# A change to a kernel

A Trainium2 kernel in raw Bass. Each change is traced through the code before it is run; then its result is given, and at the end why.

## The inputs

From the reference program:

~~~python
D_MODEL = 2048
BATCH = 1
SEQ = 256
DEPTH = 2
N_EVEN = (DEPTH + 1) // 2
N_ODD = DEPTH // 2
EPS = 1e-6
DA_WIDTH = D_MODEL // 2
DA_HEADS = 8
DA_HEAD_DIM = DA_WIDTH // DA_HEADS // 2
DA_V_DIM = 2 * DA_HEAD_DIM
ROPE_DIM = DA_HEAD_DIM // 4
ROPE_THETA = 500000.0
Q_BLOCK = 128
RW_WIDTH = D_MODEL // 2
RW_HEAD = 64
RW_HEADS = RW_WIDTH // RW_HEAD
DECAY_LORA = 64
AAA_LORA = 64
GATE_LORA = 32
RW_IN = 3 * RW_WIDTH + DECAY_LORA + AAA_LORA + GATE_LORA
RW_GN_EPS = 64e-5
EVEN_IN = 3 * DA_WIDTH + RW_IN
EVEN_OUT = DA_WIDTH + RW_WIDTH
HG_EXPAND = 128
HG_HEADS = D_MODEL // HG_EXPAND
HG_HEAD_DIM = D_MODEL // HG_HEADS
HG_CHUNK = 64
ODD_IN = 4 * D_MODEL
FFN_HIDDEN = -(-8 * D_MODEL // (3 * 256)) * 256
kernel_name = "hybrid_diffattn_rwkv7_hgrn2_swiglu"
_drawn_inputs = setup_inputs
def setup_inputs(seed: int = 0) -> dict:
    key = jax.random.key(seed)
    ks = iter(list(jax.random.split(key, 32)))
    nrm = lambda shape, scale: jax.random.normal(next(ks), shape, jnp.float32) * scale
    gain = lambda shape: 1.0 + nrm(shape, 0.02)
    D = D_MODEL
    return {
        "x": nrm((BATCH, SEQ, D), 1.0),
        "attn_norm_g": gain((DEPTH, D)),
        "ffn_norm_g": gain((DEPTH, D)),
        "final_norm_g": gain((D,)),
        "even_w_in": nrm((N_EVEN, D, EVEN_IN), D ** -0.5),
        "even_w_out": nrm((N_EVEN, EVEN_OUT, D), EVEN_OUT ** -0.5),
        "da_lambda": nrm((N_EVEN, 4, DA_HEAD_DIM), 0.1),
        "da_subln_g": gain((N_EVEN, DA_V_DIM)),
        "rw_mu": jax.random.uniform(next(ks), (N_EVEN, RW_IN), jnp.float32),
        "rw_w0": jax.random.uniform(next(ks), (N_EVEN, RW_WIDTH), jnp.float32, minval=-6.5, maxval=-1.5),
        "rw_w_up": nrm((N_EVEN, DECAY_LORA, RW_WIDTH), 0.1 * DECAY_LORA ** -0.5),
        "rw_a0": nrm((N_EVEN, RW_WIDTH), 0.1),
        "rw_a_up": nrm((N_EVEN, AAA_LORA, RW_WIDTH), 0.5 * AAA_LORA ** -0.5),
        "rw_g_up": nrm((N_EVEN, GATE_LORA, RW_WIDTH), GATE_LORA ** -0.5),
        "rw_k_k": 0.85 + nrm((N_EVEN, RW_WIDTH), 0.02),
        "rw_k_a": gain((N_EVEN, RW_WIDTH)),
        "rw_r_k": nrm((N_EVEN, RW_HEADS, RW_HEAD), 0.1),
        "rw_ln_w": gain((N_EVEN, RW_WIDTH)),
        "rw_ln_b": nrm((N_EVEN, RW_WIDTH), 0.01),
        "odd_w_in": nrm((N_ODD, D, ODD_IN), D ** -0.5),
        "odd_w_out": nrm((N_ODD, D, D), D ** -0.5),
        "hg_lower_bound": nrm((DEPTH, D), 1.0),
        "hg_norm_g": gain((N_ODD, HG_HEAD_DIM)),
        "ffn_w_gate": nrm((DEPTH, D, FFN_HIDDEN), D ** -0.5),
        "ffn_w_up": nrm((DEPTH, D, FFN_HIDDEN), D ** -0.5),
        "ffn_w_down": nrm((DEPTH, FFN_HIDDEN, D), FFN_HIDDEN ** -0.5),
    }
def setup_inputs(seed=0):
    import zlib
    import numpy as np
    out = dict(_drawn_inputs(seed))
    spreads = {}
    factors = {'ffn_norm_g': 2.744,
     'final_norm_g': 2.94,
     'da_subln_g': 3.776,
     'rw_w_up': 8.0,
     'rw_a0': 2.874,
     'rw_k_k': 7.378,
     'rw_k_a': 5.749,
     'rw_ln_w': 6.233,
     'rw_ln_b': 8.0,
     'hg_norm_g': 7.559}
    for name, (base, spread) in spreads.items():
        noise = np.random.default_rng([zlib.crc32(name.encode()), seed]).standard_normal(out[name].shape)
        drawn = base * np.exp(spread * noise) if base else spread * noise
        out[name] = __import__('jax').numpy.asarray(drawn.astype(out[name].dtype))
    for name, factor in factors.items():
        out[name] = (out[name] * factor).astype(out[name].dtype)
    return out
~~~

## The kernel

This version passes the check below. Parts that the changes do not touch are left out, as marked.

~~~python
from contextlib import ExitStack
import math
import numpy as np
import concourse.bass as bass
from concourse import mybir
F32 = mybir.dt.float32
F32R = mybir.dt.float32r
ACT = mybir.ActivationFunctionType
ALU = mybir.AluOpType
AX = mybir.AxisListType
P = 128
D = 2048
T = 256
KT = D // P
NRW = 8
NHG = 16
FB = 44
# ... lines 18 to 21 left out
HALF = KT // 2
LEVELS = 7
LAM_INIT = 0.8 - 0.6 * math.exp(0.0)
NEG_EXP_HALF = -math.exp(-0.5)
LOG_SHIFT = 24
C_ONES, C_HEAD, C_ROT = 0, 128, 256
# ... lines 28 to 38 stand in the diff
G_LB0, G_LB1 = 80, 96
G_SUB, G_HGN, G_MUW, G_MUG = 112, 113, 114, 115
G_LAM = 116
NG = G_LAM + 256
def shape_constants():
    c = np.zeros((P, C_END), np.float32)
    i = np.arange(P)
    c[:, C_ID:C_ID + P] = np.eye(P)
# ... lines 47 to 52 left out
    s, t = i[:, None], i[None, :]
    for l in range(LEVELS):
# ... lines 55 to 62 stand in the diff
    ang = (np.arange(T, dtype=np.float32)[None, :] * inv[:, None]).astype(np.float32)
    c[:, C_COS:C_COS + T] = 1.0
    for comp in range(2):
        for half in range(2):
            r = 64 * comp + 8 * half
            c[r:r + 8, C_COS:C_COS + T] = np.cos(ang)
            c[r:r + 8, C_SIN:C_SIN + T] = np.sin(ang)
    low = np.where(i[None, :] <= i[:, None], 0.0, -1e30)
    c[:, C_CAUSAL:C_CAUSAL + P] = low
    c[:, C_CAUSAL + 2 * P:C_CAUSAL + 3 * P] = low
    return c
def build(nc, xT, w_even, w_even_out, w_odd, w_odd_out, w_gu, w_down, consts, gains, par, par_ln, wa_up, g_up, out):
    with ExitStack() as ctx:
# ... lines 76 to 83 left out
        ms = sb("mix_split", [P, KT, 2, T], F32R)
        hh, hl = hs[:, :, 0], hs[:, :, 1]
        mh, ml = ms[:, :, 0], ms[:, :, 1]
        cst = sb("constants_sb", [P, C_END])
        gn = sb("gains_sb", [P, NG])
# ... lines 89 to 95 stand in the diff
            n = int(np.prod(shape))
            ap = arena[:, used[0]:used[0] + n]
            used[0] += n
            assert used[0] <= ARENA, used[0]
            if len(shape) == 2:
                ap = ap.rearrange("p (a b) -> p a b", b=shape[1])
            if len(shape) == 3:
                ap = ap.rearrange("p (a b c) -> p a b c", b=shape[1], c=shape[2])
            return ap
        def flat(ap):
            return ap.rearrange("p a b -> p (a b)")
        def bc(ap, n):
            return ap.unsqueeze(1).broadcast_to([P, n, ap.shape[1]])
# ... lines 109 to 115 left out
        e2 = take(2, P)
        AR = take(2, 2, P)
        bk = take(2, T)
        rkb = take(T)
# ... lines 120 to 128 stand in the diff
        S0 = take(P)
        yc = take(4, 64)
# ... lines 131 to 133 left out
        otmp = take(T)
# ... lines 135 to 144 left out
        prob = take(2, 3 * P)
# ... lines 146 to 149 left out
        atmp = take(T)
# ... lines 151 to 173 left out
        used[0] = ARENA - 5 * T
        nsq = take(4, T)
        nss = take(T)
        ident = cst[:, C_ID:C_ID + P]
        ones = cst[:, C_ONES:C_ONES + P]
        head_ones = cst[:, C_HEAD:C_HEAD + P]
# ... lines 180 to 185 stand in the diff
        omka = small[:, 12:13]
        nbm = small[:, 13:15]
# ... lines 188 to 202 left out
        pm = ctx.enter_context(nc.psum_tensor("mixer_banks", [P, 6 * 512], F32))
        def bank(b, n=1):
            return pm[:, b * 512:(b + n) * 512]
# ... lines 206 to 211 left out
        S = {}
        for group in (
            "consts_in gains_in x_in0 x_in1 x_in2 x_in3 credits sq sq_sum sq_total norm_ln norm_rstd h32 h_high h_low out_done",
            "lam_dve lam_act",
            "dve_once low_mixed low_acts even_scaled",
# ... lines 217 to 227 stand in the diff
            for name in group.split():
                S[name] = sem(name)
# ... lines 230 to 232 left out
        class Block:
            def __init__(self, base, i=None, step=0, kt=KT):
                self.kt = kt
# ... lines 236 to 238 left out
            def load(self, sp, src):
                sp.wait_ge(low_done, 2 * self.n + 2)
                sp.dma_start(raw[:, self.raw, 0:self.kt], src).then_inc(landed[self.raw], 16)
            def high(self, act, half):
                ks = slice(half * HALF, half * HALF + HALF)
                act.wait_ge(landed[self.raw], self.loads * 16)
                act.wait_ge(half_done, 2 * self.n + half + 1)
                act.activation(wh[:, self.res, ks], raw[:, self.raw, ks], ACT.Copy).then_inc(high_done, 1)
            def low(self, dve, half):
                ks = slice(half * HALF, half * HALF + HALF)
                dve.wait_ge(high_done, 2 * self.n + half + 1)
                dve.tensor_tensor(wl[:, self.res, ks], raw[:, self.raw, ks],
                                  wh[:, self.res, ks].bitcast(F32), ALU.subtract).then_inc(low_done, 1)
            def tile(self, pe, k, split, incs=(1, 1)):
                if k % HALF == 0:
                    pe.wait_ge(low_done, 2 * self.n + k // HALF + 1 + 2 * RAW)
                if k == 0:
                    pe.wait_ge(evac_done, self.n + 1)
                stop = k == self.kt - 1
                pe.matmul(acc[self.acc][:, 0:2 * T], wh[:, self.res, k], flat(split[:, k]), start=k == 0, stop=stop)
                last = pe.matmul(acc[self.acc][:, 0:T], wl[:, self.res, k], split[:, k, 0], start=False, stop=stop,
                                 skip_group_check=True)
                if k % HALF == HALF - 1 or k == self.kt - 1:
                    if incs[k // HALF]:
                        last.then_inc(half_done, incs[k // HALF])
            def run(self, pe, ks, split):
                half = ks[0] // HALF
                begins = ks[0] % HALF == 0
                if begins:
                    pe.wait_ge(high_done, 2 * self.n + half + 1)
                if ks[0] == 0:
                    pe.wait_ge(evac_done, self.n + 1)
                for k in ks:
                    pe.matmul(acc[self.acc][:, 0:2 * T], wh[:, self.res, k], flat(split[:, k]), start=k == 0, stop=k == self.kt - 1)
                if begins:
                    pe.wait_ge(low_done, 2 * self.n + half + 1 + 2 * RAW)
                for k in ks:
                    last = pe.matmul(acc[self.acc][:, 0:T], wl[:, self.res, k], split[:, k, 0], start=False, stop=k == self.kt - 1,
                                     skip_group_check=True)
                if ks[-1] % HALF == HALF - 1 or ks[-1] == self.kt - 1:
                    last.then_inc(half_done, 1)
            def products(self, pe, half, split):
                self.run(pe, range(half * HALF, min(self.kt, half * HALF + HALF)), split)
# ... lines 282 to 289 left out
        LOWRANK = 0
        EVEN = 2
        EVEN_OUT = EVEN + 6 * NRW
        FFN = []
        n = EVEN_OUT + KT
        for layer in range(2):
            at = []
# ... lines 297 to 300 left out
            if layer == 0:
                ODD = n
                ODD_OUT = ODD + 4 * NHG
                n = ODD_OUT + KT
        TOTAL = n
        def even_block(j, i=None):
            return lambda u: Block(EVEN + 6 * j + 6 + u, i, 12)
# ... lines 308 to 311 left out
        def _(sp):
# ... lines 313 to 321 left out
            sp.dma_start(cst[:, C_HEAD:], consts[:, C_HEAD:]).then_inc(S["consts_in"], 16)
# ... lines 323 to 333 left out
            def ffn(layer):
                first = 0
# ... lines 336 to 356 left out
        def _(pool):
# ... lines 358 to 360 left out
            def add_squares(m, rounds):
                pool.memset(nss, 0.0).then_inc(S["sq_sum"], 1)
                with pool.Fori(0, rounds) as i:
                    for u in range(4):
                        pool.wait_ge(S["sq"], m * KT + 4 * i + u + 1)
                        pool.wait_ge(S["sq_sum"], m * (KT + 1) + 4 * i + u + 1)
                        pool.tensor_tensor(nss, nss, nsq[:, u], ALU.add).then_inc(S["sq_sum"], 1)
            def even_step(j, more=True):
                def scale_next(u):
                    if more or u < 0:
                        scale(EVEN + 6 * j + 6 + u, even_dst[u], "even_scaled")
                scale_next(-1)
                pool.wait_ge(S["even_scaled"], 6 * j + 7)
                pool.wait_ge(S["at_end"], j + 1)
# ... lines 375 to 387 stand in the diff
                pool.wait_ge(S["norm_rstd"], 2 + 2 * layer)
                first = FB * layer
                for m, (gate_up, down) in zip(PASSES, FFN[layer]):
                    with pool.Fori(0, m // 2) as i:
                        for b in range(2):
                            scale(Block(gate_up + 2 * b, i, 4).n, gate32[:, b], "gate_scaled")
                            pool.wait_ge(S["hid_silu"], first + 2 * i + b + 1)
                            pool.tensor_tensor(sil[:, b], sil[:, b], nrs, ALU.mult).then_inc(S["hid_scaled"], 1)
                    first += m
# ... lines 397 to 408 left out
            waits(pool, NRW + 1, "rw_end", "at_end")
# ... lines 410 to 422 left out
        def _(act):
# ... lines 424 to 428 left out
            def high_part(k, gain):
                act.activation(hh[:, k], x[:, k], ACT.Copy, scale=gain).then_inc(S["h_high"], 1)
# ... lines 431 to 456 left out
            act.activation(thw[64:128], xm[64:128, 0], ACT.Copy).then_inc(S["low_acts"], 1)
# ... lines 458 to 461 left out
            def even_step(j, block, more=True):
# ... lines 463 to 485 left out
                act.activation(flat(Vn), bank(4)[:, 256:512], ACT.Copy).then_inc(S["rw_vn"], 1)
                high(5)
                if more:
# ... lines 489 to 499 stand in the diff
                    for c in range(2):
                        n = 2 * q + c
                        act.activation(prob[:, c, cols], prob[:, c, cols], ACT.Exp, bias=anb[:, n:n + 1], scale=0.125,
# ... lines 503 to 506 left out
                act.activation(flat(avn), bank(4)[:, 0:256], ACT.Copy).then_inc(S["at_vn"], 1)
                act.wait_ge(S["at_wT"], j + 1)
                act.activation(wt, bank(3)[:, 0:384], ACT.Copy).then_inc(S["at_wt"], 1)
# ... lines 510 to 519 left out
                act.activation(ars, aln, ACT.Exp, scale=-0.5, bias=c_ln08).then_inc(S["at_rs"], 1)
                high(11)
                z_copy(5)
                act.wait_ge(S["rw_kbT"], j + 1)
                act.activation(flat(kbn), bank(5)[:, 0:256], ACT.Copy).then_inc(S["rw_kbn"], 1)
                high(12)
                z_copy(6)
                act.wait_ge(S["rw_R0"], j + 1)
                act.activation(nR[:, 0], bank(5)[:, 256:384], ACT.Copy, scale=-1.0).then_inc(S["rw_nR0"], 1)
                act.wait_ge(S["rw_U0"], j + 1)
                act.activation(Us[:, 0], bank(5)[:, 384:512], ACT.Copy).then_inc(S["rw_Us0"], 1)
                act.wait_ge(S["rw_R1"], j + 1)
                act.activation(nR[:, 1], bank(1)[:, 0:P], ACT.Copy, scale=-1.0).then_inc(S["rw_nR1"], 1)
                act.wait_ge(S["rw_U1"], j + 1)
                act.activation(Us[:, 1], bank(2)[:, 0:P], ACT.Copy).then_inc(S["rw_Us1"], 1)
# ... lines 535 to 545 left out
                if more:
                    waits(act, j + 1, "rw_yTs", "rw_g")
# ... lines 548 to 558 left out
            def square(base, norm=None, gain=None):
                at_end = base + KT == TOTAL
# ... lines 561 to 575 left out
            def ffn(layer, gain):
                norm(1 + 2 * layer)
                first = 0
# ... lines 579 to 644 left out
        def _(dve):
# ... lines 646 to 672 left out
            l4 = gn[:, G_LAM:G_LAM + 256].rearrange("p (a b c) -> p a b c", a=2, b=2)
# ... lines 674 to 693 left out
            def even_step(j, block, more=True):
# ... lines 695 to 707 left out
                dve.wait_ge(S["rw_end"], j + 1)
                dve.wait_ge(S["rw_par"], 32 * j + 32)
                dve.tensor_scalar(omka, pj[:, P_KA:P_KA + 1], -1.0, 1.0, ALU.mult, ALU.add).then_inc(S["rw_prep"], 1)
                dve.tensor_tensor(d3, r3[:, :, 0:T], r3[:, :, 1:], ALU.subtract).then_inc(S["rw_prep"], 1)
                dve.wait_ge(S["rw_prep"], 9 * j + 2)
                for c, name in ((1, "rw_xk"), (0, "rw_xr"), (2, "rw_xv")):
                    dve.scalar_tensor_tensor(xm[:, c], d3[:, c], pj[:, P_MU + c:P_MU + c + 1], r3[:, c, 1:],
                                             ALU.mult, ALU.add).then_inc(S[name], 1)
# ... lines 716 to 720 left out
                for c in range(2):
                    dve.tensor_tensor_scan(b_sum[:, c, 1:], ones, lw[:, c * P:(c + 1) * P], 0.0, ALU.mult, ALU.add).then_inc(S["rw_b"], 1)
# ... lines 723 to 731 left out
                dve.tensor_scalar(d3[:, 0], ag, pj[:, P_KA:P_KA + 1], omka, ALU.mult, ALU.add).then_inc(S["rw_t1"], 1)
# ... lines 733 to 739 left out
                dve.tensor_tensor(bk[:, 1], d3[:, 0], flat(e2), ALU.mult).then_inc(S["rw_kt"], 1)
                dve.wait_ge(S["rw_e1"], 2 * j + 2)
                dve.tensor_tensor(AR[:, :, 1], xm[:, 0].rearrange("p (c t) -> p c t", c=2), e1[:, :, 1:], ALU.mult).then_inc(S["rw_rt"], 1)
                waits(dve, j + 1, "rw_rn", "rw_kk")
                dve.tensor_tensor(otmp, rn, rn, ALU.mult).then_inc(S["rw_prep"], 1)
                dve.wait_ge(S["rw_prep"], 9 * j + 5)
                dve.scalar_tensor_tensor(otmp, otmp, -0.5, d3[:, 2], ALU.mult, ALU.mult).then_inc(S["rw_prep"], 1)
                dve.wait_ge(S["rw_prep"], 9 * j + 6)
                dve.scalar_tensor_tensor(otmp, otmp, 1.5, rn, ALU.add, ALU.mult).then_inc(S["rw_prep"], 1)
                dve.wait_ge(S["rw_prep"], 9 * j + 7)
                dve.tensor_tensor(d3[:, 1], d3[:, 1], otmp, ALU.mult).then_inc(S["rw_prep"], 1)
                dve.wait_ge(S["rw_prep"], 9 * j + 8)
                dve.tensor_tensor(AR[:, :, 0], d3[:, 1].rearrange("p (c t) -> p c t", c=2), e1[:, :, 0:P], ALU.mult).then_inc(S["rw_at"], 1)
                dve.tensor_tensor(d3[:, 2], d3[:, 1], ag, ALU.mult).then_inc(S["rw_prep"], 1)
                dve.wait_ge(S["rw_prep"], 9 * j + 9)
                dve.tensor_tensor(bk[:, 0], d3[:, 2], flat(e2), ALU.mult).then_inc(S["rw_bt"], 1)
# ... lines 756 to 759 left out
                dve.tensor_tensor(aro, bank(3).rearrange("p (a b) -> p a b", a=2), bc(cst[:, C_SIN:C_SIN + T], 2), ALU.mult).then_inc(S["at_sin"], 1)
                dve.wait_ge(S["at_sin"], j + 1)
                dve.wait_ge(S["at_cos"], 2 * j + 2)
                dve.tensor_tensor(qk, qk, aro, ALU.add).then_inc(S["at_qk"], 1)
                evacuate(0)
                low(5)
                tri = bc(cst[:, C_TRI:C_TRI + 2 * P], 2)
                dve.wait_ge(S["rw_m1"], j + 1)
                for n in range(2):
# ... lines 769 to 781 stand in the diff
                def level(l):
# ... lines 783 to 796 stand in the diff
                dve.wait_ge(S["at_mx"], 2 * j + 2)
                dve.tensor_scalar(anb, amx, -0.125, None, ALU.mult).then_inc(S["at_nb"], 1)
# ... lines 799 to 808 left out
                for q, cols in ((0, slice(0, P)), (1, slice(P, 3 * P))):
                    dve.tensor_scalar(wq[:, cols], prob[:, 1, cols], asum[:, 2 * q + 1:2 * q + 2], None, ALU.mult).then_inc(S["at_w0"], 1)
                dve.wait_ge(S["at_w0"], 2 * j + 2)
                for q, cols in ((0, slice(0, P)), (1, slice(P, 3 * P))):
                    dve.scalar_tensor_tensor(wq[:, cols], prob[:, 0, cols], asum[:, 2 * q:2 * q + 1], wq[:, cols], ALU.mult, ALU.add).then_inc(S["at_w"], 1)
# ... lines 814 to 818 left out
                dve.wait_ge(S["at_rs"], j + 1)
                dve.tensor_tensor(on, bank(3)[:, 0:256].rearrange("p (a b) -> p a b", a=2),
                                  ars.unsqueeze(2).broadcast_to([P, 2, P]), ALU.mult).then_inc(S["at_on"], 1)
                level(4)
                evacuate(3)
# ... lines 824 to 832 stand in the diff
                level(6)
                waits(dve, j + 1, "rw_S", "rw_scl")
                dve.scalar_tensor_tensor(S0, bank(1)[:, P:2 * P], scl, head_ones, ALU.mult, ALU.mult).then_inc(S["rw_S0"], 1)
# ... lines 836 to 841 left out
                dve.tensor_tensor(yc, y4, ymean.unsqueeze(2).broadcast_to([P, 4, 64]), ALU.subtract).then_inc(S["rw_yc"], 1)
# ... lines 843 to 847 left out
                dve.tensor_tensor(yc, yc, yrs.unsqueeze(2).broadcast_to([P, 4, 64]), ALU.mult).then_inc(S["rw_yn"], 1)
                evacuate(4)
                low(13)
                waits(dve, j + 1, "rw_yTs", "rw_bv")
# ... lines 852 to 860 stand in the diff
            dve.wait_ge(S["consts_in"], 16)
            for u in range(5):
# ... lines 863 to 865 left out
            even_step(0, even_block(0))
            with dve.Fori(0, 3) as i:
                for e in range(2):
                    even_step(1 + 2 * i + e, even_block(1 + e, i))
            even_step(7, even_block(7), more=False)
            added = [0]
            def square(base, kt=KT, norm=None, gain=None):
                def one(k, u, this, ahead):
# ... lines 874 to 876 left out
                    dve.tensor_tensor(x[:, k], x[:, k], a, ALU.add).then_inc(half_added, 1)
                    dve.wait_ge(half_added, k + 1 + first)
                    dve.tensor_tensor(x[:, k], x[:, k], b, ALU.add).then_inc(evac_done, 1)
# ... lines 880 to 884 left out
                first = added[0]
                added[0] += KT
                at_end = base + KT == TOTAL
# ... lines 888 to 892 left out
            def ffn(layer, gain):
                first = FB * layer
                for m, (gate_up, down) in zip(PASSES, FFN[layer]):
                    with dve.Fori(0, m // 2) as i:
                        for b in range(2):
# ... lines 898 to 908 left out
                            dve.tensor_scalar(mh[:, 2 * i + b], hid32[:, b], 1.0, None, ALU.mult).then_inc(S["hid_high"], 1)
                            dve.wait_ge(S["hid_high"], n + 1)
                            dve.tensor_tensor(ml[:, 2 * i + b], hid32[:, b], mh[:, 2 * i + b].bitcast(F32), ALU.subtract).then_inc(S["hid_done"], 1)
# ... lines 912 to 918 left out
            dve.tensor_tensor(base_mask, base_mask, level_mask(0), ALU.add).then_inc(S["dve_once"], 1)
# ... lines 920 to 1019 left out
        def _(pe):
            def norm(m):
                first = (LOWRANK, FFN[0][0][0], ODD, FFN[1][0][0], None)[m]
# ... lines 1023 to 1040 left out
            def even_step(j, block, more=True):
                done = [0]
                def dense(n):
                    for part in range(done[0] // HALF, (done[0] + n - 1) // HALF + 1):
                        ks = range(max(done[0], part * HALF) % KT, (min(done[0] + n, part * HALF + HALF) - 1) % KT + 1)
# ... lines 1046 to 1050 left out
                pe.wait_ge(S["at_end"], j + 1)
# ... lines 1052 to 1056 left out
                pe.matmul(bank(3), rot, flat(aqk), start=True, stop=True).then_inc(S["at_rot"], 1)
                dense(8)
                pe.wait_ge(S["rw_sq"], j + 1)
                pe.matmul(bank(2)[:, 0:T], head_ones, d3[:, 2], start=True, stop=True).then_inc(S["rw_ss"], 1)
                pe.wait_ge(S["rw_xv"], j + 1)
                for c in range(2):
                    last = transposed(bank(4)[:, 256 + c * P:256 + (c + 1) * P], xm[:, 2, c * P:(c + 1) * P])
                last.then_inc(S["rw_vt"], 1)
                dense(24)
                waits(pe, j + 1, "rw_at", "rw_bt", "rw_rt", "rw_kt", "rw_sig", "rw_a")
                hc = [(h, c) for h in range(2) for c in range(2)]
                for n, (h, c) in enumerate(hc):
                    rows, cols = slice(64 * h, 64 * h + 64), slice(c * P, (c + 1) * P)
                    last = pe.matmul(bank(n // 2)[:, (n % 2) * 256:(n % 2) * 256 + 256], bk[rows, 0, cols],
# ... lines 1071 to 1079 stand in the diff
                    rows, cols = slice(64 * h, 64 * h + 64), slice(c * P, (c + 1) * P)
                    last = pe.matmul(bank(2 + n // 2)[:, (n % 2) * 256:(n % 2) * 256 + 256], bk[rows, 1, cols],
                                     AR[rows, c].rearrange("p a b -> p (a b)"), start=True, stop=True)
                last.then_inc(S["rw_m2"], 1)
                dense(3)
                pe.wait_ge(S["rw_T0"], 3 * j + 2)
                waits(pe, j + 1, "at_qk")
                for c in range(2):
                    rows = slice(64 * c, 64 * c + 64)
                    pe.matmul(bank(4 + c)[:, 0:P], qk[rows, 0, 0:P], qk[rows, 1, 0:P], start=True, stop=True)
# ... lines 1090 to 1109 stand in the diff
                dense(3)
# ... lines 1111 to 1114 left out
                pe.wait_ge(S["at_sm"], 2 * j + 2)
# ... lines 1116 to 1136 left out
                pe.wait_ge(S["at_on"], j + 1)
                for q in range(2):
                    last = transposed(bank(4)[:, q * P:(q + 1) * P], on[:, q])
                last.then_inc(S["at_oT"], 1)
# ... lines 1141 to 1144 left out
                transposed(bank(5)[:, 0:P], bk[:, 1, 0:P])
                transposed(bank(5)[:, P:2 * P], bk[:, 0, 0:P]).then_inc(S["rw_kbT"], 1)
                dense(4)
                z(6)
                pe.wait_ge(S["rw_kbn"], j + 1)
                for h in range(2):
                    last = pe.matmul(bank(5)[:, 256 + 64 * h:320 + 64 * h], KTR[:, 2 * h, 0:P], Vn[:, 0, 64 * h:64 * h + 64], start=True, stop=True)
                last.then_inc(S["rw_R0"], 1)
                dense(3)
                txt(6)
                dense(4)
# ... lines 1156 to 1162 stand in the diff
                pe.matmul(bank(1)[:, P:2 * P], kbn[:, 0], Vn[:, 0], start=True, stop=False)
                pe.matmul(bank(1)[:, P:2 * P], kbn[:, 1], Us[:, 0], start=False, stop=True).then_inc(S["rw_S"], 1)
                for h in range(2):
                    o, v = bank(2)[:, 256 + 64 * h:320 + 64 * h], slice(64 * h, 64 * h + 64)
                    pe.matmul(o, KTR[:, 2 * h, P:2 * P], Vn[:, 0, v], start=True, stop=False)
                    pe.matmul(o, LTR[:, 2 * h, P:2 * P], Us[:, 0, v], start=False, stop=True)
                dense(2)
                pe.wait_ge(S["rw_S0"], j + 1)
                pe.matmul(bank(1)[:, 0:P], AR[:, 1, 0], S0, start=True, stop=False, skip_group_check=True)
                for h in range(2):
                    last = pe.matmul(bank(1)[:, 64 * h:64 * h + 64], KTR[:, 2 * h + 1, 0:P], Vn[:, 1, 64 * h:64 * h + 64],
                                     start=False, stop=True, skip_group_check=True)
                last.then_inc(S["rw_R1"], 1)
# ... lines 1176 to 1182 stand in the diff
                pe.matmul(bank(2)[:, 384:512], AR[:, 1, 1], S0, start=True, stop=False, skip_group_check=True)
                for h in range(2):
                    o, v = bank(2)[:, 384 + 64 * h:448 + 64 * h], slice(64 * h, 64 * h + 64)
                    pe.matmul(o, KTR[:, 2 * h + 1, P:2 * P], Vn[:, 1, v], start=False, stop=False, skip_group_check=True)
                    last = pe.matmul(o, LTR[:, 2 * h + 1, P:2 * P], Us[:, 1, v], start=False, stop=True, skip_group_check=True)
                last.then_inc(S["rw_y"], 1)
                pe.matmul(bank(0)[:, 0:T], head_ones, rkb, start=True, stop=True).then_inc(S["rw_bonus"], 1)
                pe.wait_ge(S["rw_late"], 32 * j + 32)
                pe.matmul(bank(1)[:, 0:T], gu[0:32], sgl[0:32], start=True, stop=True).then_inc(S["rw_g"], 1)
                dense(KT * 6 - done[0])
                pe.wait_ge(S["rw_yn"], j + 1)
                for c in range(2):
                    last = transposed(bank(1)[:, 256 + c * P:256 + (c + 1) * P], flat(yc)[:, c * P:(c + 1) * P])
# ... lines 1196 to 1204 stand in the diff
                    for n in range(base + skip, base + 4):
                        for half in range(2):
                            Block(n, kt=kt).products(pe, half, split)
                    return
                with pe.Fori(0, rounds) as i:
                    for u in range(4):
                        for half in range(2):
                            Block(base + u, i, 4, kt=kt).products(pe, half, split)
            def ffn(layer):
                norm(1 + 2 * layer)
                first = FB * layer
                for m, (gate_up, down) in zip(PASSES, FFN[layer]):
                    if gate_up == FFN[layer][0][0]:
                        run(gate_up, 1, hs, skip=2)
# ... lines 1219 to 1227 stand in the diff
            norm(2)
            def odd_step(h, last=False):
                def dense(first, end):
# ... lines 1231 to 1242 stand in the diff
                    for c in range(2):
                        cols = slice(c * P, (c + 1) * P)
# ... lines 1245 to 1250 stand in the diff
                pe.matmul(bank(5)[:, 384:512], A01, In[:, 0], start=True, stop=False)
                pe.matmul(bank(5)[:, 384:512], AM[:, 0, P:T], In[:, 1], start=False, stop=True).then_inc(S["hg_o"], 1)
# ... lines 1253 to 1258 left out
            for n in range(2, 4):
                for half in range(2):
                    Block(ODD + n).products(pe, half, hs)
            with pe.Fori(0, NHG - 1) as h:
# ... lines 1263 to 1269 stand in the diff
           rw_w_up, rw_a0, rw_a_up, rw_g_up, rw_k_k, rw_k_a, rw_r_k, rw_ln_w, rw_ln_b, odd_w_in, odd_w_out,
           hg_lower_bound, hg_norm_g, ffn_w_gate, ffn_w_up, ffn_w_down):
    import concourse.bacc as bacc
    from concourse.bass_utils import run_bass_kernel_spmd as run
    a = np.asarray
# ... lines 1275 to 1280 left out
    lowrank = blocks(np.concatenate([we[:, 6144:6304], np.zeros((D, 96), np.float32)], 1))
    cols = [blocks(we[:, n * 1024:(n + 1) * 1024]) for n in range(6)]
    order = [cols[g][j] for j in range(NRW) for g in (3, 4, 5, 0, 1, 2)]
    w_even = np.concatenate([lowrank, np.stack(order)])
# ... lines 1285 to 1290 left out
    for at, v in ((G_ATT0, attn_norm_g[0]), (G_FFN0, ffn_norm_g[0]), (G_ATT1, attn_norm_g[1]), (G_FFN1, ffn_norm_g[1]),
                  (G_FIN, final_norm_g), (G_LB0, hg_lower_bound[0]), (G_LB1, hg_lower_bound[1]), (G_SUB, da_subln_g[0]),
                  (G_HGN, hg_norm_g[0]), (G_MUW, mu[3072:3200])):
# ... lines 1294 to 1314 left out
~~~

## The check

Each version is built for the chip and then run in the instruction-level simulator with its race detector on. The run must end, and the outputs must be finite and agree with the reference within bounds. A version can fail by a data race, a semaphore race, a deadlock, NaN or inf, wrong values, a read of memory that it has not written, or a refusal by the build. The simulator fills memory that was never written with NaN and refuses most reads of bytes that still belong to an earlier tile.

## Change 1, to the kernel above

~~~diff
--- before.py
+++ after.py
@@ -28,11 +28,13 @@
 C_LVL = 384
 C_ID = C_LVL + LEVELS * P
 C_TRI = C_ID + P
-C_LOW0 = C_TRI + 2 * P
-C_COS = C_LOW0 + P
+C_COS = C_TRI + 2 * P
 C_SIN = C_COS + T
 C_CAUSAL = C_SIN + T
-C_END = C_CAUSAL + 3 * P
+C_HALF = C_CAUSAL + 3 * P
+C_LOW0 = C_HALF + 6 * 64
+C_IDH = C_LOW0 + 64
+C_END = C_IDH + 64
 P_MU, P_W0, P_A0, P_KK, P_KA, P_RK = 0, 3, 4, 5, 6, 7
 NPAR = 8
 G_ATT0, G_FFN0, G_ATT1, G_FFN1, G_FIN = 0, 16, 32, 48, 64
@@ -55,8 +57,12 @@
         b = 1 << l
         m = (s // (2 * b) == t // (2 * b)) & ((s // b) % 2 == 0) & ((t // b) % 2 == 1)
         c[:, C_LVL + l * P:C_LVL + (l + 1) * P] = m
+        halves = lambda a: np.concatenate([a[:64, :64], a[64:, 64:]])
+        if l < 6:
+            c[:, C_HALF + 64 * l:C_HALF + 64 * (l + 1)] = halves(m)
         if l == 0:
-            c[:, C_LOW0:C_LOW0 + P] = m.T
+            c[:, C_LOW0:C_LOW0 + 64] = halves(m.T)
+            c[:, C_IDH:C_IDH + 64] = halves(np.eye(P))
     c[:, C_TRI:C_TRI + P] = s < t
     c[:, C_TRI + P:C_TRI + 2 * P] = s <= t
     inv = (1.0 / (np.float32(500000.0) ** (np.arange(0, 16, 2, dtype=np.float32) / np.float32(16)))).astype(np.float32)
@@ -89,7 +95,7 @@
         small = sb("small", [P, 96])
         x = sb("x_residual", [P, KT, T])[:]
         nrs = sb("norm_scale", [P, T])[:]
-        ARENA = 16785
+        ARENA = 16273
         arena = sb("arena", [P, ARENA])
         used = [0]
         def take(*shape):
@@ -120,9 +126,11 @@
         Vn = take(2, P)
         LTR = take(4, 2 * P)
         KTR = take(4, 2 * P)
-        TT = take(4, 2, P)
-        Xb = take(2, 4, P)
-        Zs = take(4, P)
+        TT = take(4, 2, 64)
+        Xb = take(2, 4, 64)
+        Zs = take(4, 64)
+        Ld = take(4, 64)
+        Tf = take(4, P)
         nR = take(2, P)
         Us = take(2, P)
         kbn = take(2, P)
@@ -180,6 +188,9 @@
         rot = cst[:, C_ROT:C_ROT + P]
         def level_mask(l):
             return cst[:, C_LVL + l * P:C_LVL + (l + 1) * P]
+        def half_mask(l):
+            return cst[:, C_HALF + 64 * l:C_HALF + 64 * (l + 1)]
+        HALVES = (slice(0, 64), slice(64, P))
         c_eps, c_gn, c_ln08, c_shift = (small[:, i:i + 1] for i in range(4))
         nlam = small[:, 7:8]
         lamt = small[:, 8:12]
@@ -217,11 +228,11 @@
             "gate_scaled hid_silu hid_scaled hid_prod hid_high hid_done hg_scaled",
             "rw_par rw_late rw_xr rw_xk rw_xv rw_za rw_sig rw_a rw_b rw_mid rw_e1 rw_e2 rw_ebm rw_scl rw_sq rw_kk",
             "rw_ss rw_ssmax rw_ssln rw_rn rw_prep rw_t1 rw_at rw_bt rw_kt rw_rt rw_rk rw_bonus rw_bv rw_vt rw_vn",
-            "rw_m1 rw_m2 rw_m3 rw_LTR rw_KTR rw_T0 rw_TT rw_X rw_Z rw_Zs rw_TXT rw_kbT rw_kbn rw_R0 rw_nR0 rw_U0 rw_Us0",
+            "rw_m1 rw_m2 rw_m3 rw_LTR rw_L rw_KTR rw_T0 rw_TT rw_Tf rw_X rw_Z rw_Zs rw_TXT rw_kbT rw_kbn rw_R0 rw_nR0 rw_U0 rw_Us0",
             "rw_S rw_S0 rw_R1 rw_nR1 rw_U1 rw_Us1 rw_y rw_ymean rw_yc rw_ysq rw_yvar rw_yln rw_yrs rw_yn rw_yT rw_yTs",
-            "rw_sum rw_g rw_out rw_hi rw_end",
+            "rw_sum rw_g rw_out rw_end",
             "at_rot at_sin at_cos at_qk at_s at_sm at_mx at_nb at_p at_rc at_w0 at_w at_wT at_wt at_vT at_vn at_o at_ss at_ln",
-            "at_rs at_on at_oT at_out at_hi at_end",
+            "at_rs at_on at_oT at_out at_end",
             "hg_par hg_sig hg_silu hg_lf hg_k hg_b hg_D hg_E hg_X hg_mm hg_AM hg_AT hg_A01 hg_iT hg_In hg_o hg_ss",
             "hg_ln hg_rs hg_on hg_oT hg_out hg_hi hg_end",
         ):
@@ -375,13 +386,16 @@
                 for c in range(2):
                     pool.tensor_tensor(qk[:, c], aqk[:, c], cst[:, C_COS:C_COS + T], ALU.mult).then_inc(S["at_cos"], 1)
                 scale_next(0)
-                scale_next(1)
-                pool.wait_ge(S["rw_LTR"], 2 * j + 2)
-                for l in range(1, LEVELS):
+                pool.wait_ge(S["rw_L"], 2 * j + 2)
+                for l in range(1, LEVELS - 1):
                     pool.wait_ge(S["rw_Z"], 6 * j + max(l - 2, 0))
-                    pool.tensor_tensor(Xb[:, l % 2], LTR[:, :, 0:P], bc(level_mask(l), 4), ALU.mult).then_inc(S["rw_X"], 1)
-                    if l == 4:
-                        scale_next(2)
+                    pool.tensor_tensor(Xb[:, l % 2], Ld, bc(half_mask(l), 4), ALU.mult).then_inc(S["rw_X"], 1)
+                    if l in (2, 4):
+                        scale_next(l // 2)
+                pool.wait_ge(S["rw_TT"], 7 * j + 6)
+                pool.tensor_tensor(Tf.rearrange("p n (a b) -> p n a b", a=2), TT[:, :, 1].unsqueeze(2).broadcast_to([P, 4, 2, 64]),
+                                   head_ones.rearrange("p (a b) -> p a b", a=2).unsqueeze(1).broadcast_to([P, 4, 2, 64]),
+                                   ALU.mult).then_inc(S["rw_Tf"], 1)
                 scale_next(3)
                 scale_next(4)
             def ffn(layer):
@@ -489,11 +503,15 @@
                     waits(act, j + 1, "rw_rk", "rw_t1", "rw_kk", "rw_sq", "rw_a")
                     act.dma_start(wa, wa_up[j + 1]).then_inc(S["rw_par"], 16)
                     act.dma_start(pj, par[j + 1]).then_inc(S["rw_par"], 16)
+                act.wait_ge(S["rw_LTR"], 2 * j + 2)
+                for r in HALVES:
+                    act.activation(Ld[r], LTR[r, :, r], ACT.Copy).then_inc(S["rw_L"], 1)
                 high(6)
                 high(7)
                 def z_copy(l):
+                    rows = slice(0, P) if l < LEVELS - 1 else HALVES[1]
                     act.wait_ge(S["rw_Z"], 6 * j + l)
-                    act.activation(flat(Zs), bank(2), ACT.Copy).then_inc(S["rw_Zs"], 1)
+                    act.activation(flat(Zs)[rows], bank(2)[rows, 0:256], ACT.Copy).then_inc(S["rw_Zs"], 1)
                 z_copy(1)
                 act.wait_ge(S["at_nb"], j + 1)
                 for q, cols in enumerate((slice(0, P), slice(P, 3 * P))):
@@ -769,13 +787,13 @@
                     dve.tensor_tensor(LTR[:, 2 * n:2 * n + 2], bank(n).rearrange("p (a b) -> p a b", a=2), tri, ALU.mult).then_inc(S["rw_LTR"], 1)
                 dve.wait_ge(S["rw_m3"], j + 1)
                 for h in range(2):
-                    dve.tensor_tensor(TT[:, 2 * h:2 * h + 2, 0], bank(5 - h)[:, 0:T].rearrange("p (a b) -> p a b", a=2),
-                                      bc(cst[:, C_LOW0:C_LOW0 + P], 2), ALU.mult).then_inc(S["rw_T0"], 1)
-                dve.wait_ge(S["rw_LTR"], 2 * j + 2)
-                dve.tensor_tensor(TT[:, :, 1], LTR[:, :, 0:P], bc(level_mask(0), 4), ALU.mult).then_inc(S["rw_T0"], 1)
+                    dve.tensor_tensor(TT[:, 2 * h:2 * h + 2, 0], bank(4 + h)[:, 0:P].rearrange("p (c k) -> p c k", c=2),
+                                      bc(cst[:, C_LOW0:C_LOW0 + 64], 2), ALU.mult).then_inc(S["rw_T0"], 1)
+                dve.wait_ge(S["rw_L"], 2 * j + 2)
+                dve.tensor_tensor(TT[:, :, 1], Ld, bc(half_mask(0), 4), ALU.mult).then_inc(S["rw_T0"], 1)
                 dve.wait_ge(S["rw_T0"], 3 * j + 3)
                 t8 = TT.rearrange("p a b c -> p (a b) c")
-                dve.tensor_tensor(t8, bc(ident, 8), t8, ALU.subtract).then_inc(S["rw_TT"], 1)
+                dve.tensor_tensor(t8, bc(cst[:, C_IDH:C_IDH + 64], 8), t8, ALU.subtract).then_inc(S["rw_TT"], 1)
                 dve.wait_ge(S["rw_m2"], j + 1)
                 for n in range(2):
                     dve.tensor_tensor(KTR[:, 2 * n:2 * n + 2], bank(2 + n).rearrange("p (a b) -> p a b", a=2), tri, ALU.mult).then_inc(S["rw_KTR"], 1)
@@ -783,14 +801,14 @@
                     dve.wait_ge(S["rw_TXT"], 6 * j + l)
                     if l < LEVELS - 1:
                         t = TT.rearrange("p a b c -> p (a b c)")
-                        dve.tensor_tensor(t, t, bank(0, 2), ALU.subtract).then_inc(S["rw_TT"], 1)
+                        dve.tensor_tensor(t, t, bank(0), ALU.subtract).then_inc(S["rw_TT"], 1)
                     else:
-                        t = TT[:, :, 1]
-                        dve.tensor_tensor(t, t, bank(0, 2).rearrange("p (a b c) -> p a b c", a=4, b=2)[:, :, 1], ALU.subtract).then_inc(S["rw_TT"], 1)
+                        dve.wait_ge(S["rw_Tf"], j + 1)
+                        dve.tensor_scalar(Tf[0:64, :, 64:P], bank(0)[0:64, 0:256].rearrange("p (n c) -> p n c", n=4), -1.0, None, ALU.mult).then_inc(S["rw_TT"], 1)
                 low(6)
                 dve.wait_ge(S["at_s"], j + 1)
                 for c in range(2):
-                    dve.tensor_tensor(prob[:, c], bank(4 + c)[:, 0:384], cst[:, C_CAUSAL:C_END], ALU.add).then_inc(S["at_sm"], 1)
+                    dve.tensor_tensor(prob[:, c], bank(4 + c)[:, 0:384], cst[:, C_CAUSAL:C_HALF], ALU.add).then_inc(S["at_sm"], 1)
                 dve.wait_ge(S["at_sm"], 2 * j + 2)
                 dve.reduce_max(amx[:, 0:2], prob[:, :, 0:P], AX.X).then_inc(S["at_mx"], 1)
                 dve.reduce_max(amx[:, 2:4], prob[:, :, P:3 * P], AX.X).then_inc(S["at_mx"], 1)
@@ -824,9 +842,9 @@
                 low(11)
                 dve.wait_ge(S["at_oT"], j + 1)
                 dve.tensor_scalar(atmp, bank(4)[:, 0:256], gn[:, G_SUB:G_SUB + 1], None, ALU.mult).then_inc(S["at_out"], 1)
-                dve.wait_ge(S["at_out"], j + 1)
-                dve.tensor_scalar(mh[:, j], atmp, 1.0, None, ALU.mult).then_inc(S["at_hi"], 1)
-                dve.wait_ge(S["at_hi"], j + 1)
+                dve.wait_ge(S["at_out"], 2 * j + 1)
+                dve.tensor_scalar(mh[:, j], atmp, 1.0, None, ALU.mult).then_inc(S["at_out"], 1)
+                dve.wait_ge(S["at_out"], 2 * j + 2)
                 dve.tensor_tensor(ml[:, j], atmp, mh[:, j].bitcast(F32), ALU.subtract).then_inc(S["at_end"], 1)
                 level(5)
                 low(12)
@@ -852,9 +870,9 @@
                 dve.tensor_tensor(yT, yT, rkb, ALU.add).then_inc(S["rw_sum"], 1)
                 waits(dve, j + 1, "rw_sum", "rw_g")
                 dve.tensor_tensor(otmp, yT, bank(1)[:, 0:T], ALU.mult).then_inc(S["rw_out"], 1)
-                dve.wait_ge(S["rw_out"], j + 1)
-                dve.tensor_scalar(mh[:, NRW + j], otmp, 1.0, None, ALU.mult).then_inc(S["rw_hi"], 1)
-                dve.wait_ge(S["rw_hi"], j + 1)
+                dve.wait_ge(S["rw_out"], 2 * j + 1)
+                dve.tensor_scalar(mh[:, NRW + j], otmp, 1.0, None, ALU.mult).then_inc(S["rw_out"], 1)
+                dve.wait_ge(S["rw_out"], 2 * j + 2)
                 dve.tensor_tensor(ml[:, NRW + j], otmp, mh[:, NRW + j].bitcast(F32), ALU.subtract).then_inc(S["rw_end"], 1)
             dve.wait_ge(S["lam_act"], 2)
             dve.tensor_scalar(homl, hlb, -1.0, 1.0, ALU.mult, ALU.add)
@@ -1071,9 +1089,11 @@
                                      AR[rows, c].rearrange("p a b -> p (a b)"), start=True, stop=True)
                 last.then_inc(S["rw_m1"], 1)
                 pe.wait_ge(S["rw_vn"], j + 1)
-                for n, (h, c) in enumerate(hc):
-                    rows, cols = slice(64 * h, 64 * h + 64), slice(c * P, (c + 1) * P)
-                    last = pe.matmul(bank(5 - h)[:, c * P:(c + 1) * P], AR[rows, c, 0], bk[rows, 0, cols], start=True, stop=True)
+                for b in range(2):
+                    for c in range(2):
+                        for h in range(2):
+                            rows, at = HALVES[h], slice(c * P + 64 * b, c * P + 64 * b + 64)
+                            last = pe.matmul(bank(4 + h)[HALVES[b], 64 * c:64 * c + 64], AR[rows, c, 0, HALVES[b]], bk[rows, 0, at], start=True, stop=True)
                 last.then_inc(S["rw_m3"], 1)
                 waits(pe, j + 1, "at_sin", "rw_ssmax")
                 for n, (h, c) in enumerate(hc):
@@ -1090,20 +1110,32 @@
                     last = pe.matmul(bank(4 + c)[:, P:3 * P], qk[rows, 0, P:T], qk[rows, 1], start=True, stop=True)
                 last.then_inc(S["at_s"], 1)
                 def z(l):
-                    pe.wait_ge(S["rw_X"], 6 * j + l)
                     pe.wait_ge(S["rw_TT"], 7 * j + l)
+                    if l == LEVELS - 1:
+                        for n in range(4):
+                            last = pe.matmul(bank(2)[64:P, 64 * n:64 * n + 64], LTR[0:64, n, 64:P], TT[0:64, n, 0], start=True, stop=True)
+                        last.then_inc(S["rw_Z"], 1)
+                        return
+                    pe.wait_ge(S["rw_X"], 5 * j + l)
                     if l == 1:
                         pe.wait_ge(S["rw_KTR"], 2 * j + 2)
                     for n in range(4):
-                        last = pe.matmul(bank(2)[:, n * P:(n + 1) * P], Xb[:, l % 2, n], TT[:, n, 0], start=True, stop=True)
+                        for r in HALVES:
+                            last = pe.matmul(bank(2)[r, 64 * n:64 * n + 64], Xb[r, l % 2, n], TT[r, n, 0], start=True, stop=True)
                     last.then_inc(S["rw_Z"], 1)
                 def txt(l):
                     pe.wait_ge(S["rw_Zs"], 6 * j + l)
+                    if l == LEVELS - 1:
+                        for n in range(4):
+                            last = pe.matmul(bank(0)[0:64, 64 * n:64 * n + 64], Zs[64:P, n], TT[64:P, n, 1], start=True, stop=True)
+                        last.then_inc(S["rw_TXT"], 1)
+                        return
                     for n in range(4):
-                        o = bank(0, 2)[:, n * 256:(n + 1) * 256]
-                        if l < LEVELS - 1:
-                            pe.matmul(o[:, 0:P], TT[:, n, 1], Zs[:, n], start=True, stop=True)
-                        last = pe.matmul(o[:, P:2 * P], Zs[:, n], TT[:, n, 1], start=True, stop=True)
+                        o = bank(0)[:, n * P:(n + 1) * P]
+                        for r in HALVES:
+                            pe.matmul(o[r, 0:64], TT[r, n, 1], Zs[r, n], start=True, stop=True)
+                        for r in HALVES:
+                            last = pe.matmul(o[r, 64:P], Zs[r, n], TT[r, n, 1], start=True, stop=True)
                     last.then_inc(S["rw_TXT"], 1)
                 dense(3)
                 z(1)
@@ -1156,7 +1188,7 @@
                 pe.wait_ge(S["rw_TT"], 7 * j + 7)
                 pe.wait_ge(S["rw_nR0"], j + 1)
                 for h in range(2):
-                    last = pe.matmul(bank(5)[:, 384 + 64 * h:448 + 64 * h], TT[:, 2 * h, 1], nR[:, 0, 64 * h:64 * h + 64], start=True, stop=True)
+                    last = pe.matmul(bank(5)[:, 384 + 64 * h:448 + 64 * h], Tf[:, 2 * h], nR[:, 0, 64 * h:64 * h + 64], start=True, stop=True)
                 last.then_inc(S["rw_U0"], 1)
                 dense(2)
                 pe.wait_ge(S["rw_Us0"], j + 1)
@@ -1176,7 +1208,7 @@
                 dense(2)
                 pe.wait_ge(S["rw_nR1"], j + 1)
                 for h in range(2):
-                    last = pe.matmul(bank(2)[:, 64 * h:64 * h + 64], TT[:, 2 * h + 1, 1], nR[:, 1, 64 * h:64 * h + 64], start=True, stop=True)
+                    last = pe.matmul(bank(2)[:, 64 * h:64 * h + 64], Tf[:, 2 * h + 1], nR[:, 1, 64 * h:64 * h + 64], start=True, stop=True)
                 last.then_inc(S["rw_U1"], 1)
                 dense(2)
                 pe.wait_ge(S["rw_Us1"], j + 1)
@@ -1196,9 +1228,8 @@
                 last.then_inc(S["rw_yT"], 1)
             pe.wait_ge(S["consts_in"], 16)
             even_step(0, even_block(0))
-            with pe.Fori(0, 3) as i:
-                for e in range(2):
-                    even_step(1 + 2 * i + e, even_block(1 + e, i))
+            for j in range(1, NRW - 1):
+                even_step(j, even_block(j))
             even_step(7, even_block(7), more=False)
             def run(base, rounds, split, kt=KT, skip=0):
                 if rounds == 1:
@@ -1219,9 +1250,13 @@
                         run(gate_up + 4, m // 2 - 1, hs)
                     else:
                         run(gate_up, m // 2, hs)
+                    pe.wait_ge(S["hid_done"], first + HALF)
+                    Block(down, kt=m).products(pe, 0, ms)
                     first += m
                     pe.wait_ge(S["hid_done"], first)
-                    run(down, KT // 4, ms, kt=m)
+                    Block(down, kt=m).products(pe, 1, ms)
+                    run(down, 1, ms, kt=m, skip=1)
+                    run(down + 4, KT // 4 - 1, ms, kt=m)
             waits(pe, NRW + 1, "rw_end", "at_end")
             run(EVEN_OUT, KT // 4, ms)
             ffn(0)
@@ -1231,12 +1266,16 @@
                     for part in range(first // HALF, 0 if last else (end - 1) // HALF + 1):
                         ks = range(max(first, part * HALF) % KT, (min(end, part * HALF + HALF) - 1) % KT + 1)
                         Block(ODD + 4 + part * HALF // KT, h, 4).run(pe, ks, hs)
+                def out_tiles(b, ks, incs):
+                    for k in ks if last else ():
+                        Block(ODD_OUT + b).tile(pe, k, ms, incs)
                 pe.wait_ge(S["hg_end"], h + 1)
                 pe.wait_ge(S["hg_scaled"], 4 * h + 2)
                 for c in range(2):
                     prod = transposed(bank(5)[:, c * P:(c + 1) * P], hi[:, c * P:(c + 1) * P])
                 prod.then_inc(S["hg_iT"], 1)
                 dense(0, 32)
+                out_tiles(0, range(KT - 1), (1, 2))
                 pe.wait_ge(S["hg_X"], 14 * h + 14)
                 pe.matmul(bank(4)[:, 0:P], XX[:, 6, 0:P], XX[:, 6, P:T], start=True, stop=True)
                 for l in range(6):
@@ -1245,6 +1284,7 @@
                         prod = pe.matmul(pm[:, l * T + c * P:l * T + (c + 1) * P], XX[:, l or 7, cols], XX[:, l, cols], start=True, stop=True)
                 prod.then_inc(S["hg_mm"], 1)
                 dense(32, 46)
+                out_tiles(1, range(KT - 1), (0, 1))
                 pe.wait_ge(S["hg_AT"], 3 * h + 3)
                 waits(pe, h + 1, "hg_A01", "hg_In")
                 pe.matmul(bank(5)[:, 256:384], AM[:, 0, 0:P], In[:, 0], start=True, stop=True)
@@ -1263,7 +1303,10 @@
                 odd_step(h)
             odd_step(NHG - 1, last=True)
             pe.wait_ge(S["hg_end"], NHG + 1)
-            run(ODD_OUT, KT // 4, ms)
+            Block(ODD_OUT).tile(pe, KT - 1, ms, (1, 2))
+            Block(ODD_OUT + 1).tile(pe, KT - 1, ms, (0, 1))
+            run(ODD_OUT, 1, ms, skip=2)
+            run(ODD_OUT + 4, KT // 4 - 1, ms)
             ffn(1)
             norm(4)
 def kernel(x, attn_norm_g, ffn_norm_g, final_norm_g, even_w_in, even_w_out, da_lambda, da_subln_g, rw_mu, rw_w0,
~~~

### Trace

1. Hunks in order.
- Constants: `C_LOW0` shrinks to 64 columns; `C_HALF` (6×64) and `C_IDH` are added; `C_END` grows by 384.
- `shape_constants` fills these with diagonal halves.
- `ARENA` goes from 16785 to 16273.
- `TT`, `Xb`, `Zs` become 64 wide; `Ld` and `Tf` are new.
- `half_mask`, `HALVES`.
- Semaphores: `rw_L`, `rw_Tf` added; `rw_hi`, `at_hi` removed.
- Pool: five `Xb` levels, `scale_next(1)` moved, `Tf` built.
- ACT: `Ld` copies; `z_copy` narrowed.
- DVE: `TT` start from `bank(4 + h)`; `level` reads `bank(0)`; causal slice; `at_out`, `rw_out` count twice per step.
- PE: m3, `z`, `txt` in 64×64 tiles; U0/U1 read `Tf`; even loop unrolled; first down block split; `ODD_OUT` blocks 0 and 1 started early.

2. Space. The old buffers take 1024+1024+512 = 2560 floats. The new ones take 512+512+256+256+512 = 2048. The difference of 512 equals 16785−16273. With 384 more constants, the total falls by 128 floats. The semaphore count is unchanged. The takes in lines 151 to 173 are left out.

3. Values. `LTR[:, n, 0:P]` holds L[s,t] for s<t. `Ld[r] = LTR[r, :, r]` takes the two diagonal blocks. m3 writes `bank(4 + h)[HALVES[b], 64c:64c+64]` from columns `cP+64b`. That fills columns 0:128 on all partitions, and DVE reads them as `(c k)` into n = 2h+c. In `txt`, head n gets columns 128n:128n+64 for slot 0 and the next 64 for slot 1. This matches `(a b c)` of `TT`: 512 floats, one bank. At level 6, Z[64:,0:64] = L[0:64,64:]ᵀ·T0 of block 0. The upper-right block is Zᵀ·T1 of block 1, and it is negated into `Tf[0:64, :, 64:P]`, where the old value was 0. `Tf`'s diagonal blocks are `TT[:, :, 1]` times `head_ones`, whose fill lines are left out; its use for per-head sums implies a block-diagonal mask. The algebra equals the old recursion.

4. Is `Ld` ordered? ACT waits `rw_LTR` ≥ 2j+2 (2, 8, 16 for j = 0, 3, 7) and adds 2 to `rw_L`. Pool and DVE both wait 2j+2. The last old reader is Pool's level 5 of step j−1. The chain is `rw_X`, `z(5)`, `rw_Zs`, `rw_TXT`, DVE's wait in `level(5)`, then the next `LTR` increment. The overwrite is covered.

5. Can ACT's new wait ahead of `high(6)` close a cycle? `LTR` needs m1. DVE issues `LTR` after `low(5)` and before `low(6)`, and `run` waits on `low_done` when a half begins. So m1 needs no half past 5, and `high(5)` precedes the new wait. DVE's `rw_L` wait depends only on `LTR`, which it has already issued. No cycle forms.

6. Counts. `rw_X` gains 5 per step, and `z(l)` waits 5j+l: 1..5 at j=0, 36..40 at j=7. `rw_Z`, `rw_Zs` and `rw_TXT` stay at 6, `rw_TT` at 1+6 = 7. `Xb[:, l % 2]` waits `rw_Z` ≥ 6j+l−2, its slot's last reader. `z(6)` drops the `rw_X` wait and reads `LTR` directly. It is ordered through `rw_L`, `rw_T0` and `rw_TT` ≥ 7j+6.

7. `Tf`. Pool writes all of it after `rw_TT` ≥ 7j+6, which is `level(5)`; `TT` is final then. DVE waits `rw_Tf` ≥ j+1 before its corner write, and PE waits 7j+7 before U0. The previous step's U1 read precedes this step's `rw_TXT` increments, since matmuls complete in program order (the Trainium skill, "PSUM — Partial Sum Buffer"). The next step's `TT` writes follow DVE's `rw_Tf` wait. Pool's operands are all SBUF, start at partition 0 and have three free dimensions. `scale_next(3)` now follows `level(5)`, and DVE's `evacuate(3)` lies before that. The bodies of `scale` and `evacuate` are left out.

8. Do the row tiles collide in PSUM? The same page states that writes from different row tiles of one tiling mode into one bank and quadrant raise the error. It also quotes AWS's stricter wording, which names the whole bank. m3 keeps row tile h in bank 4+h. In `z` and `txt`, rows 0:64 write partitions 0:64 and rows 64:128 write partitions 64:128 of one bank, so the quadrants are disjoint. The crossed tiles at level 6 are alone: `z(6)` waits `rw_TT` 7j+6, which follows `z_copy(5)`, and `txt(6)` waits `rw_Zs` 6j+6, which follows `level(5)`. `z(1)` waits `rw_KTR`. All are single `start=True` matmuls, so cleared bits do no harm. `z_copy(6)` and `level(6)` read only the written halves. Tile positions are 0 or 64, as "TensorE: Matmul & The Clock Gate" in the Trainium skill requires. m3 waits `rw_vn`, and `at_s` waits `rw_T0` ≥ 3j+2, the two bank reads. By the measured rule this closes; a per-bank reading would not.

9. `at_out`, `rw_out`. At j=0 the waits are 1 and 2; at j=7 they are 15 and 16. The second increment is issued after the wait for the first, so each value has one source. No other waiter appears in the printed lines.

10. Unrolling. The old block index was 6(1+e)+12i, and the new one is 6j with j = 1+2i+e. These are equal for j = 1..6.

11. Down projection. Half 0 reads `ms[:, 0:8]` after `hid_done` ≥ first+8, and DVE increments in index order. Half 1 waits first+m. Blocks run as down, down+1..3 (`skip=1`), then three rounds of four, 16 in all. PE has issued every gate/up block before these waits, so nothing upstream needs it further.

12. Early `ODD_OUT` tiles. At h=15, `hg_end` ≥ 16 against the final 17 means heads 0..14 are done, matching k = 0..14. `half_done` gains 1 (block 0, k=7), 0, then 2 and 1 at the two k=15 tiles, a total of 4. The jump of 2 fires when block 0 and half 0 of block 1 are complete, which is what that count means. The `evac_done` waits fall where `dense(0, 32)` has them in other steps, or later. Whether ACT and DVE issue `high`/`low` for these two blocks before needing `hg_mm` or `hg_o` is in lines left out.

13. Weighing. No printed line gives a certain fault. The possible ones, in order met, are a per-bank objection to the alternating row tiles in `z`/`txt`, then a stall on `low_done` in the last odd step. The riskiest new access is `pe.matmul(bank(2)[r, 64 * n:64 * n + 64], Xb[r, l % 2, n], TT[r, n, 0], ...)`. It is closed by the shared slice `r`, which keeps each row tile on its own quadrants, by `pe.wait_ge(S["rw_TT"], 7 * j + l)` and `pe.wait_ge(S["rw_X"], 5 * j + l)`, and at l=1 by the wait on `rw_KTR`. The version is expected to pass.

Verdict before the run: it passes the check (chance of passing: 64 in 100).

### Result

The version passed the check. It also gave the right result on a Trainium2 chip.

## Why change 1 passed

A near version failed with a data race:

~~~text
PsumBankConflict: PSUM bank conflict (core 0): DVE READ(mixer_banks) and the earlier Activation READ(mixer_banks) both use PSUM bank 2, partitions 0-31, and nothing orders them: the earlier instruction is Activation instruction #68 and engine DVE is only synchronized with Activation instructions through #64.
Prior Instruction I-1946 : ACT Activation out=[dt.float32@arena_set+5895:[[16017, 64], [1, 256]]] in=[dt.float32@mixer_banks_set+64:[[3072, 64], [256, 4], [1, 64]], 0, 1, 0] func=ActivationFunctionType.Copy  update:S[rw_L]++1
[cut]
~~~

From that version to this one (the hunks that bear on the fault; 9 others are left out):

~~~diff
--- before.py
+++ after.py
@@ -505,8 +504,7 @@
                     act.dma_start(wa, wa_up[j + 1]).then_inc(S["rw_par"], 16)
                     act.dma_start(pj, par[j + 1]).then_inc(S["rw_par"], 16)
-                act.wait_ge(S["rw_m1"], j + 1)
-                l4 = bank(0, 2).rearrange("p (n c) -> p n c", n=4)
-                act.activation(Ld, l4[:, :, 0:64], ACT.Copy).then_inc(S["rw_L"], 1)
-                act.activation(Lx[0:64], l4[0:64, :, 64:P], ACT.Copy).then_inc(S["rw_L"], 1)
+                act.wait_ge(S["rw_LTR"], 2 * j + 2)
+                for r in HALVES:
+                    act.activation(Ld[r], LTR[r, :, r], ACT.Copy).then_inc(S["rw_L"], 1)
                 high(6)
                 high(7)
@@ -785,15 +783,16 @@
                 low(5)
                 tri = bc(cst[:, C_TRI:C_TRI + 2 * P], 2)
-                m4 = bank(0, 2).rearrange("p (n c) -> p n c", n=4)
                 dve.wait_ge(S["rw_m1"], j + 1)
-                dve.tensor_tensor(TT[:, :, 1], m4[:, :, 0:64], bc(half_mask(0), 4), ALU.mult).then_inc(S["rw_T0"], 1)
+                for n in range(2):
+                    dve.tensor_tensor(LTR[:, 2 * n:2 * n + 2], bank(n).rearrange("p (a b) -> p a b", a=2), tri, ALU.mult).then_inc(S["rw_LTR"], 1)
                 dve.wait_ge(S["rw_m3"], j + 1)
                 for h in range(2):
                     dve.tensor_tensor(TT[:, 2 * h:2 * h + 2, 0], bank(4 + h)[:, 0:P].rearrange("p (c k) -> p c k", c=2),
                                       bc(cst[:, C_LOW0:C_LOW0 + 64], 2), ALU.mult).then_inc(S["rw_T0"], 1)
+                dve.wait_ge(S["rw_L"], 2 * j + 2)
+                dve.tensor_tensor(TT[:, :, 1], Ld, bc(half_mask(0), 4), ALU.mult).then_inc(S["rw_T0"], 1)
                 dve.wait_ge(S["rw_T0"], 3 * j + 3)
                 t8 = TT.rearrange("p a b c -> p (a b) c")
                 dve.tensor_tensor(t8, bc(cst[:, C_IDH:C_IDH + 64], 8), t8, ALU.subtract).then_inc(S["rw_TT"], 1)
-                dve.tensor_tensor(RTR, m4[:, :, P:2 * P], bc(cst[:, C_TRI + P:C_TRI + 2 * P], 4), ALU.mult).then_inc(S["rw_RTR"], 1)
                 dve.wait_ge(S["rw_m2"], j + 1)
                 for n in range(2):
~~~

The easiest break was `Ld`, a new ACT copy of the m1 products. Here only DVE reads those banks, `dve.tensor_tensor(LTR[:, 2 * n:2 * n + 2], bank(n)...`, as it did before the change, when no printed ACT line read them at that point. ACT copies from SBUF, `LTR[r, :, r]`, behind `act.wait_ge(S["rw_LTR"], 2 * j + 2)`. DVE then takes `Ld` behind `rw_L`.

The near version let both engines read `bank(0, 2)` after `rw_m1` alone, ACT through `l4` and DVE through `m4`. The prior instruction in the message, with offset `+64`, pattern `[[3072, 64], [256, 4], [1, 64]]` and `S[rw_L]++1`, is the `Lx[0:64]` copy. The DVE instruction is cut; it is likely an `m4` read, into `TT[:, :, 1]` or `RTR`. The message's bank 2 is likely `bank(0)`, with the six mixer banks starting at hardware bank 2; the allocation before them is left out.

The rule comes from the Trainium skill, "PSUM — Partial Sum Buffer", and the message agrees: two engines on one bank and quadrant collide, even when both only read. Such readers mostly get wrong data on the chip. The near version on a chip: not run.

The trace in hindsight. The forecast was right. Steps 4 and 8 decided it. Step 4 named the `rw_LTR` wait, but never noted that the SBUF source keeps ACT off banks DVE reads.

Step 6 is false in "waits `rw_Z` ≥ 6j+l−2, its slot's last reader". At l=1 the wait is 6j, by `max(l - 2, 0)`. At l=2 the last reader is the previous `z(4)`, count 6j−2. Both waits are stronger than needed. Step 5 is too strong in "depends only on `LTR`": ACT runs in order, so `rw_L` also needs ACT's earlier waits, such as `rw_rk` and `rw_kk` under `if more`; the pass shows that no cycle formed.

Steps 3 (`head_ones`), 5, 7 (`scale`, `evacuate`), 9 and 12 rested on left-out lines.

The pass settles the `low_done` stall and shows that the checker accepts row tiles on disjoint quadrants of one bank. The chip run was also right.

To carry over. When a change gives a matmul result a second consumer engine, check whether ACT and DVE both read the same PSUM bank and quadrant behind the producer's semaphore alone. One must be ordered after the other, directly or through another engine, or read the other's SBUF copy, or a different bank or quadrant.
